# A change to a kernel

A Trainium2 kernel in Tile. Each change is traced through the code before it is run; then its result is given, and at the end why.

## The inputs

From the reference program:

~~~python
D_MODEL = 1024
BATCH = 1
SEQ = 512
DEPTH = 1
MLA_HEADS = 8
MLA_Q_RANK = 384
MLA_KV_RANK = 256
MLA_NOPE_DIM = 64
MLA_ROPE_DIM = 32
MLA_V_DIM = 64
MLA_QK_DIM = MLA_NOPE_DIM + MLA_ROPE_DIM
FOX_HEADS = 8
FOX_HEAD_DIM = 64
FOX_WIDTH = FOX_HEADS * FOX_HEAD_DIM
MIX_WIDTH = MLA_HEADS * MLA_V_DIM + FOX_WIDTH
ROPE_THETA = 10000.0
BLOCK_Q = 128
IN_SPLITS = (MLA_Q_RANK, MLA_KV_RANK, MLA_ROPE_DIM, FOX_WIDTH, FOX_WIDTH, FOX_WIDTH, FOX_HEADS)
IN_WIDTH = sum(IN_SPLITS)
PEER_HEADS = 8
N_KEYS = 128
N_EXPERTS = N_KEYS * N_KEYS
PEER_QDIM = 256
PEER_HALF = PEER_QDIM // 2
PEER_TOPK = 16
PEER_CHUNK = 64
EPS = 1e-6
kernel_name = "hybrid_mla_fox_peer_adaln_layer"
_drawn_inputs = setup_inputs
def setup_inputs(seed: int = 0) -> dict:
    key = jax.random.key(seed)
    ks = jax.random.split(key, 24)
    f32 = jnp.float32
    D = D_MODEL
    def nrm(k, shape, scale):
        return jax.random.normal(k, shape, f32) * scale
    def gain(k, n):
        return 1.0 + 0.02 * jax.random.normal(k, (n,), f32)
    x = jax.random.normal(ks[0], (BATCH, SEQ, D), f32)
    c = jax.random.normal(ks[1], (BATCH, D), f32)
    offset = jax.random.randint(ks[2], (BATCH, 1), 0, 1024, dtype=jnp.int32)
    positions = (offset + jnp.arange(SEQ, dtype=jnp.int32)[None, :]).astype(jnp.int32)
    return {
        "x": x,
        "c": c,
        "positions": positions,
        "w_ada": nrm(ks[3], (D, 6 * D), 0.5 * D ** -0.5),
        "b_ada": nrm(ks[4], (6 * D,), 0.01),
        "norm1_g": gain(ks[5], D),
        "w_in": nrm(ks[6], (D, IN_WIDTH), D ** -0.5),
        "mla_qa_g": gain(ks[7], MLA_Q_RANK),
        "mla_kva_g": gain(ks[8], MLA_KV_RANK),
        "w_uq": nrm(ks[9], (MLA_Q_RANK, MLA_HEADS * MLA_QK_DIM), MLA_Q_RANK ** -0.5),
        "w_ukv": nrm(ks[10], (MLA_KV_RANK, MLA_HEADS * (MLA_NOPE_DIM + MLA_V_DIM)), MLA_KV_RANK ** -0.5),
        "mla_q_g": gain(ks[11], MLA_QK_DIM),
        "mla_k_g": gain(ks[12], MLA_QK_DIM),
        "fox_q_g": gain(ks[13], FOX_HEAD_DIM),
        "fox_k_g": gain(ks[14], FOX_HEAD_DIM),
        "b_f": 2.0 + 0.5 * jax.random.normal(ks[15], (FOX_HEADS,), f32),
        "w_o": nrm(ks[16], (MIX_WIDTH, D), MIX_WIDTH ** -0.5),
        "norm2_g": gain(ks[17], D),
        "w_pq": nrm(ks[18], (D, PEER_HEADS * PEER_QDIM), D ** -0.5),
        "sub_keys": nrm(ks[19], (PEER_HEADS, 2, N_KEYS, PEER_HALF), PEER_HALF ** -0.5),
        "peer_u": nrm(ks[20], (N_EXPERTS, D), D ** -0.5),
        "peer_v": nrm(ks[21], (N_EXPERTS, D), PEER_HEADS ** -0.5),
    }
def setup_inputs(seed=0):
    import zlib
    import numpy as np
    out = dict(_drawn_inputs(seed))
    spreads = {}
    factors = {'b_ada': 5.929,
     'norm1_g': 8.0,
     'mla_qa_g': 8.0,
     'mla_kva_g': 8.0,
     'mla_q_g': 8.0,
     'mla_k_g': 8.0,
     'fox_q_g': 8.0,
     'fox_k_g': 8.0,
     'b_f': 4.512,
     'norm2_g': 6.703}
    for name, (base, spread) in spreads.items():
        noise = np.random.default_rng([zlib.crc32(name.encode()), seed]).standard_normal(out[name].shape)
        drawn = base * np.exp(spread * noise) if base else spread * noise
        out[name] = __import__('jax').numpy.asarray(drawn.astype(out[name].dtype))
    for name, factor in factors.items():
        out[name] = (out[name] * factor).astype(out[name].dtype)
    return out
~~~

## The kernel

This version passes the check below. Parts that the changes do not touch are left out, as marked.

~~~python
import math
from contextlib import ExitStack
import numpy as np
import concourse.bass as bass
import concourse.bacc as bacc
import concourse.tile as tile
from concourse import mybir
from concourse.bass_utils import run_bass_kernel_spmd
F32 = mybir.dt.float32
F32R = mybir.dt.float32r
F16 = mybir.dt.float16
I32 = mybir.dt.int32
U16 = mybir.dt.uint16
AF = mybir.ActivationFunctionType
OP = mybir.AluOpType
AX = mybir.AxisListType
PSUM = bass.MemoryType.PSUM
P = 128
S = 512
D = 1024
KD = D // P
NT = S // P
H = 8
QR, KVR, ND, RD, VD = 384, 256, 64, 32, 64
QK = ND + RD
FD = 64
EPS = 1e-6
NK = 128
TOPK = 16
NE = NK * NK
PAIRS = [(a, b) for a in range(TOPK) for b in range(TOPK) if (a + 1) * (b + 1) <= TOPK]
NP = len(PAIRS)
BIG = 1e30
SPARSE = 3
DENSE = [0, 1, 2]
ND_T = len(DENSE) * P
GT = 16
NG = ND_T // GT
GI = 8
GSCALE = 4096.0
OT = 8
AHEAD = 10
def pair_runs():
    runs, col, a = [], 0, 0
    while a < TOPK:
        nb = TOPK // (a + 1)
        a2 = a
        while a2 < TOPK and TOPK // (a2 + 1) == nb:
            a2 += 1
        runs.append((col, a, a2 - a, nb))
        col += (a2 - a) * nb
        a = a2
    return runs
def pipe(tasks, lag=1):
    live, tasks, n = [], iter(tasks), 0
    while True:
        t = next(tasks, None)
        if t is not None:
            live.append((n, t))
        elif not live:
            return
        for s, g in reversed(live):
            if (n - s) % lag == 0 and next(g, live) is live:
                live = [x for x in live if x[1] is not g]
        n += 1
        yield
class Layer:
    def __init__(self, ctx, tc, I, out):
        self.tc, self.nc, self.I, self.out = tc, tc.nc, I, out
        pool = lambda name, bufs=1, **k: ctx.enter_context(tc.tile_pool(name=name, bufs=bufs, **k))
        self.cp = pool("cp")
        self.w8p = pool("w8", 6)
        self.k4p = pool("k4", 23)
        self.k3p = pool("k3", 6)
        self.k2p = pool("k2", 7)
        self.wk = pool("wk", 2)
        self.ps = pool("ps", 8, space=PSUM)
        self.dr = pool("dr", 1, space=bass.MemoryType.DRAM)
    def bank(self, shape=(P, 512), name="bank"):
        return self.ps.tile(list(shape), F32, name=name, tag="bank")
    def k4(self, shape, name, dt=F32):
        return self.k4p.tile(list(shape), dt, name=name, tag="k4")
    def k3(self, shape, name, dt=F32):
        return self.k3p.tile(list(shape), dt, name=name, tag="k3")
    def k2(self, shape, name, dt=F32):
        return self.k2p.tile(list(shape), dt, name=name, tag="k2")
    def w8(self, shape, name, dt=F32):
        return self.w8p.tile(list(shape), dt, name=name, tag="w")
    def sm(self, shape, name, dt=F32, bufs=None):
        return self.wk.tile(list(shape), dt, name=name, tag=name, **({"bufs": bufs} if bufs else {}))
    def rsqrt(self, out, ss, n, inv):
        g = self.nc.gpsimd
        t = self.sm([P, 16], "rst", bufs=4)[:, :n]
        g.tensor_scalar(t, ss, inv, EPS, op0=OP.mult, op1=OP.add)
        g.tensor_tensor(out=out, in0=t, in1=self.mhalf[:, :n], op=OP.pow)
    def transposes(self, srcs, evac, rows=P):
        for j0 in range(0, len(srcs), 4):
            n = min(4, len(srcs) - j0)
            pb = self.bank()
            for j in range(n):
                self.nc.tensor.transpose(pb[:rows, j * P:(j + 1) * P], srcs[j0 + j], self.ident)
            evac(j0, n, pb[:rows, :n * P].rearrange("p (n t) -> p n t", n=n))
    def ecopy(self, dst, src, i=0):
        if i % 2:
            self.nc.vector.tensor_copy(dst, src)
        else:
            self.nc.scalar.copy(dst, src)
    def into(self, dst, i=0):
        return lambda j, n, p: self.ecopy(dst[:, j:j + n, :], p, i + j // 4)
    def scaled(self, dst, a, b=None):
        def f(j, n, p):
            for q in range(n):
                d, s, x = dst[:, j + q, :], p[:, q, :], j + q
                if x % 2:
                    if b is None:
                        self.nc.vector.tensor_scalar(d, s, a[:, x:x + 1], None, op0=OP.mult)
                    else:
                        self.nc.vector.tensor_scalar(d, s, a[:, x:x + 1], b[:, x:x + 1], op0=OP.mult, op1=OP.add)
                else:
                    self.nc.scalar.activation(d, s, AF.Identity, scale=a[:, x:x + 1],
                                              bias=0.0 if b is None else b[:, x:x + 1])
        return f
    def mm(self, pb, lhs, rhs, kd):
        for k in range(kd):
            self.nc.tensor.matmul(pb, lhs(k), rhs(k), start=(k == 0), stop=(k == kd - 1))
    def setup(self):
        nc, cp, I = self.nc, self.cp, self.I
        v = nc.vector
        self.csb = cp.tile([P, KD], F32, name="csb")
        nc.sync.dma_start(self.csb, I["c"])
        self.cols = cp.tile([P, 6 * KD], F32, name="cols")
        nc.sync.dma_start(self.cols, I["cols"])
        nc.scalar.activation(self.csb, self.csb, AF.Silu)
        self.x = [None] * NT
        self.mods = {}
        self.mhalf = cp.tile([P, 16], F32, name="mhalf")
        v.memset(self.mhalf, -0.5)
        jp = self.k4([P, P], "jp")
        nc.gpsimd.iota(jp, pattern=[[1, P]], base=0, channel_multiplier=-1, allow_small_or_imprecise_dtypes=True)
        self.ident = cp.tile([P, P], F32, name="ident")
        v.tensor_scalar(self.ident, jp, 0.0, None, op0=OP.is_equal)
        self.tri = cp.tile([P, P], F32, name="tri")
        v.tensor_scalar(self.tri, jp, 0.0, None, op0=OP.is_ge)
        self.ones = cp.tile([P, P], F32, name="ones")
        v.memset(self.ones, 1.0)
        self.mask = cp.tile([P, S], F32, name="mask")
        v.memset(self.mask, 0.0)
        v.tensor_scalar(self.mask[:, S - P:], jp, 0.0, BIG, op0=OP.is_gt, op1=OP.mult)
        self.io = cp.tile([P, P], F32, name="io")
        nc.gpsimd.iota(self.io, pattern=[[1, P]], base=0, channel_multiplier=0, allow_small_or_imprecise_dtypes=True)
        self.io16 = cp.tile([P, NK, OT], F16, name="io16")
        v.tensor_copy(self.io16, self.io[:, :, None].to_broadcast([P, NK, OT]))
        self.qcol_a = cp.tile([QK, 1], F32, name="qcol_a")
        self.qcol_b = cp.tile([FD + 2, 1], F32, name="qcol_b")
        g = cp.tile([ND, 4], F32, name="gcols")
        nc.sync.dma_start(g, I["gcols"])
        v.memset(self.qcol_a, -QK ** -0.5)
        v.memset(self.qcol_b, 1.0)
        v.memset(self.qcol_b[FD:FD + 1], -1.0)
        v.scalar_tensor_tensor(out=self.qcol_a[:ND], in0=g[:, 0:1], scalar=-QK ** -0.5, in1=g[:, 1:2],
                               op0=OP.mult, op1=OP.mult)
        v.scalar_tensor_tensor(out=self.qcol_b[:FD], in0=g[:, 2:3], scalar=-FD ** -0.5, in1=g[:, 3:4],
                               op0=OP.mult, op1=OP.mult)
        self.latg = cp.tile([P, 5], F32, name="latg")
        nc.sync.dma_start(self.latg, I["lat_g"])
        self.bf = cp.tile([P, H], F32, name="bf")
        nc.sync.dma_start(self.bf, I["b_f"].to_broadcast([P, H]))
        self.logf = [cp.tile([P, H], F32, name=f"logf{i}") for i in range(NT)]
        self.rope_tables()
    def rope_tables(self):
        nc, cp, I = self.nc, self.cp, self.I
        v = nc.vector
        hf = RD // 2
        n = NT * hf
        pos = cp.tile([P, NT], I32, name="pos")
        nc.sync.dma_start(pos, I["pos"])
        frq = cp.tile([P, hf], F32, name="frq")
        nc.sync.dma_start(frq, I["inv_freq"].to_broadcast([P, hf]))
        rg = self.k3([P, 2 * RD], "rg")
        nc.sync.dma_start(rg, I["rope_g"].to_broadcast([P, 2 * RD]))
        posf = cp.tile([P, NT], F32, name="posf")
        v.tensor_copy(posf, pos)
        work = self.k3([P, 5, n], "ropework")
        r, kf, rc, sn, cs = (work[:, j] for j in range(5))
        for i in range(NT):
            v.tensor_scalar(r[:, i * hf:(i + 1) * hf], frq, posf[:, i:i + 1], None, op0=OP.mult)
        magic = 1.5 * 2.0 ** 23
        v.tensor_scalar(kf, r, 1.0 / (2.0 * math.pi), magic, op0=OP.mult, op1=OP.add)
        v.tensor_scalar(kf, kf, magic, None, op0=OP.subtract)
        left = 2.0 * math.pi
        for _ in range(3):
            m, e = math.frexp(left)
            part = math.floor(m * 256) / 256 * 2.0 ** e
            left -= part
            v.scalar_tensor_tensor(out=r, in0=kf, scalar=-part, in1=r, op0=OP.mult, op1=OP.add)
        v.scalar_tensor_tensor(out=r, in0=kf, scalar=-float(np.float32(left)), in1=r, op0=OP.mult, op1=OP.add)
        top = 3.1415925
        v.tensor_scalar(rc, r, math.pi / 2, -2.0 * math.pi, op0=OP.is_gt, op1=OP.mult)
        v.scalar_tensor_tensor(out=rc, in0=r, scalar=math.pi / 2, in1=rc, op0=OP.add, op1=OP.add)
        for src, dst in ((r, sn), (rc, cs)):
            v.tensor_scalar(src, src, -top, top, op0=OP.max, op1=OP.min)
            nc.scalar.activation(dst, src, AF.Sin)
        sn, cs = (t.rearrange("p (a b) -> p a b", a=NT) for t in (sn, cs))
        self.rope = {}
        for j, name in enumerate("qk"):
            g1 = rg[:, j * RD:j * RD + hf][:, None, :].to_broadcast([P, NT, hf])
            g2 = rg[:, j * RD + hf:(j + 1) * RD][:, None, :].to_broadcast([P, NT, hf])
            c = cp.tile([P, NT, RD], F32, name="rc_" + name)
            s = cp.tile([P, NT, RD], F32, name="rs_" + name)
            v.tensor_tensor(out=c[:, :, :hf], in0=cs, in1=g1, op=OP.mult)
            v.tensor_tensor(out=c[:, :, hf:], in0=cs, in1=g2, op=OP.mult)
            v.scalar_tensor_tensor(out=s[:, :, :hf], in0=sn, scalar=-1.0, in1=g2, op0=OP.mult, op1=OP.mult)
            v.tensor_tensor(out=s[:, :, hf:], in0=sn, in1=g1, op=OP.mult)
            self.rope[name] = (c, s)
    def load(self, out, in_):
        with self.tc.issue_after(self.last_load.ins):
            self.nc.sync.dma_start(out, in_)
    def wload(self, src):
        kd, n = src.shape[1:]
        step = min(4, 2048 // n)
        parts = []
        for k in range(0, kd, step):
            w = self.w8([P, min(step, kd - k), n], "w")
            self.last_load = self.nc.sync.dma_start(w, src[:, k:min(kd, k + step), :])
            parts.append(w)
        return lambda k: parts[k // step][:, k % step, :]
    def mod_sums(self, w, n=KD):
        v = self.nc.vector
        acc = self.k3([P, 512], "macc")
        v.tensor_scalar(acc, w(0), self.csb[:, 0:1], None, op0=OP.mult)
        for k in range(1, n):
            v.scalar_tensor_tensor(out=acc, in0=w(k), scalar=self.csb[:, k:k + 1], in1=acc, op0=OP.mult, op1=OP.add)
        return acc
    def mod_cols(self, j, name, bias, gain=None, n=KD):
        nc = self.nc
        t = self.mods[name] = self.mods.get(name) or self.cp.tile([P, KD], F32, name=name)
        for half in range(2):
            w = self.wload(self.I["w_ada"][j, half])
            acc = self.mod_sums(w, n)
            yield
            pb = self.bank()
            cs = slice(half * 4, half * 4 + 4)
            for q in range(4):
                qs = slice(q * P, (q + 1) * P)
                for k in range(n, KD):
                    nc.tensor.matmul(pb[:, q:q + 1], w(k)[:, qs], self.csb[:, k:k + 1], start=(k == n), stop=False)
                nc.tensor.matmul(pb[:, q:q + 1], acc[:, qs], self.ones[:, 0:1], start=(n == KD), stop=True)
            nc.vector.tensor_tensor(out=t[:, cs], in0=pb[:, :4], in1=self.cols[:, bias * KD:][:, cs], op=OP.add)
            if gain is not None:
                nc.vector.scalar_tensor_tensor(out=t[:, cs], in0=t[:, cs], scalar=1.0,
                                               in1=self.cols[:, gain * KD:][:, cs], op0=OP.add, op1=OP.mult)
    def mod_row(self, j, name, row):
        nc = self.nc
        t = self.k4([P, D], name)
        self.mods[name] = t
        for half in range(2):
            c = slice(half * 512, (half + 1) * 512)
            b = self.k3([P, 512], name + "b")
            acc = self.mod_sums(self.wload(self.I["w_ada"][j, half]))
            self.load(b, self.I["rows"][row:row + 1, c].to_broadcast([P, 512]))
            yield
            pb = self.bank()
            nc.tensor.matmul(pb, self.ones, acc, start=True, stop=True)
            nc.vector.tensor_tensor(out=t[:, c], in0=pb, in1=b, op=OP.add)
    def normed_T(self, dst, x, a, b):
        nc = self.nc
        h = self.k4([P, D], "xn")
        ss, rstd = self.sm([P, 1], "nss"), self.sm([P, 1], "nrs")
        nc.scalar.activation(h, x, AF.Square, accum_out=ss)
        self.rsqrt(rstd, ss, 1, 1.0 / D)
        nc.vector.tensor_scalar(h, x, rstd, None, op0=OP.mult)
        yield
        self.transposes([h[:, k * P:(k + 1) * P] for k in range(KD)], self.scaled(dst, a, b))
    def weights(self, name, src=None):
        if name not in self.wt:
            self.wt[name] = self.wload(self.I[name] if src is None else src)
        return self.wt[name]
    def hidden(self, i, T):
        T["hT"] = self.k4([P, KD, P], "hT")
        x = self.k4([P, D], "x")
        if i < 2:
            self.nc.sync.dma_start(x, self.I["x"][i * P:(i + 1) * P, :])
        else:
            self.load(x, self.I["x"][i * P:(i + 1) * P, :])
        yield from self.normed_T(T["hT"], x, self.mods["a1"], self.mods["b1"])
    def latent_q(self, i, T):
        nc, v = self.nc, self.nc.vector
        w = self.weights("w_c0")
        pq = self.bank()
        self.mm(pq[:, :QR], lambda k: T["hT"][:, k, :], lambda k: w(k), KD)
        T["cl"] = cl = self.k3([P, QR + KVR], "cl")
        T["ssl"] = ss = self.sm([P, 3], "ssl", bufs=NT)
        rs = self.sm([P, 1], "rslq")
        nc.scalar.activation(cl[:, :QR], pq[:, :QR], AF.Square, accum_out=ss[:, 0:1], scale=QR ** -0.5)
        self.rsqrt(rs, ss[:, 0:1], 1, 1.0)
        v.tensor_scalar(cl[:, :QR], pq[:, :QR], rs, None, op0=OP.mult)
        yield
    def latent_k(self, i, T):
        nc, v = self.nc, self.nc.vector
        n1 = KVR + RD + H
        w = self.weights("w_c1")
        pk = self.bank()
# ... lines 303 to 339 left out
    def mla_tile(self, i, T):
# ... lines 341 to 344 left out
        HQ = H // 2
# ... lines 346 to 368 left out
        hf = RD // 2
# ... lines 370 to 388 left out
        self.head_transposes(T["Qa"], qa, QK, self.qcol_a)
    def head_transposes(self, dst, src, rows, gain):
        def ev(j, n, p):
            if gain is None:
                self.nc.vector.tensor_copy(dst[:, j:j + n, :], p)
            else:
                self.nc.scalar.activation(dst[:, j:j + n, :], p, AF.Identity, scale=gain)
        self.transposes([src[:, h, :] for h in range(H)], ev, rows)
# ... lines 397 to 414 left out
    def fox_v(self, i, T):
        w = self.weights("w_fv")
        pb = self.bank()
        self.mm(pb, lambda k: T["hT"][:, k, :], lambda k: w(k), KD)
        self.nc.scalar.copy(T["V"][:, 1].rearrange("p h d -> p (h d)"), pb)
        yield
    def head(self, i, T, g, h):
        nc, v = self.nc, self.nc.vector
        n = (i + 1) * P
        Q, K = (("Qa", "Ka"), ("Qb", "Kb"))[g]
        A = T[i].setdefault("att", {})
# ... lines 426 to 462 left out
    def heads(self, i, T):
        return [self.head(i, T, g, h) for g in range(2) for h in range(H)]
    def out_proj(self, i, T, half):
        nc = self.nc
        if half == 0:
# ... lines 468 to 474 left out
        nc.vector.tensor_tensor(out=t, in0=pb, in1=self.mods["g1"][:, cs], op=OP.mult)
        nc.gpsimd.tensor_tensor(out=self.x[i][:, cs], in0=self.x[i][:, cs], in1=t, op=OP.add)
        if half == 1:
            nc.sync.dma_start(self.xd[i], self.x[i])
        yield
    def queries(self, group, T, c):
        nc = self.nc
        n = len(group) * P
        G = T[group[0]]
# ... lines 484 to 495 left out
        for a in range(len(group)):
            pb = self.bank()
            for j in range(4):
                nc.tensor.matmul(pb[:, j * NK:(j + 1) * NK], qT[:, j, a * P:(a + 1) * P], keys[:, j, :],
                                 start=True, stop=True)
            i = group[a]
            sc = T[i]["sc", c] = self.k2([P, 4, NK], "sc")
            nc.scalar.copy(sc.rearrange("p a b -> p (a b)"), pb)
    def best(self, i, T, c):
        if c == 0:
            T["tv"] = self.sm([P, H, 2, TOPK], "tv", bufs=2)
            T["ti"] = self.sm([P, H, 2, TOPK], "ti", U16, bufs=2)
        for j in range(4):
            s2 = self.sm([P, NK], "sc2", bufs=1)
            h, z = 2 * c + j // 2, j % 2
            self.top16(T["sc", c][:, j, :], s2, T["tv"][:, h, z], T["ti"][:, h, z])
    def choose(self, i, T):
        ids, gate = (self.cp.tile([P, H, TOPK], dt, name=x + str(i)) for x, dt in (("ids", I32), ("gate", F32)))
        for hh in range(2):
            hs = slice(4 * hh, 4 * hh + 4)
            yield from self.select(T["tv"][:, hs], T["ti"][:, hs], ids[:, hs], gate[:, hs])
        self.chosen[i] = tuple(t.rearrange("p h k -> p (h k)") for t in (ids, gate))
    def hidden2(self, i, group, T):
        nc = self.nc
# ... lines 520 to 522 left out
        hT, a = T[group[0]]["h2T"], group.index(i)
        yield from self.normed_T(full, self.x[i], self.mods["a2"], self.mods["b2"])
        for q in range(2):
            nc.gpsimd.tensor_copy(hT[q][:, :, a * P:(a + 1) * P], full[:, q * 4:(q + 1) * 4, :])
        if i == SPARSE:
            self.h2 = self.k4([P, KD, P], "h2")
            self.transposes([full[:, k, :] for k in range(KD)], self.into(self.h2))
        else:
            nc.sync.dma_start(self.hd[i], full)
    def dense_h2(self):
        nc = self.nc
        self.hhi, self.hlo = ([self.k4([P, 2, ND_T], x, F32R) for _ in range(4)] for x in ("hhi", "hlo"))
        for i in DENSE:
            h = self.k4([P, KD, P], "h2r")
            nc.sync.dma_start(h, self.hd[i])
            t = DENSE.index(i) * P
            for q in range(4):
                hi, lo, src = self.hhi[q][:, :, t:t + P], self.hlo[q][:, :, t:t + P], h[:, 2 * q:2 * q + 2]
                nc.scalar.copy(hi, src)
                nc.vector.tensor_tensor(out=lo, in0=src, in1=hi, op=OP.subtract)
    def top16(self, src, scratch, vals, idx):
        v = self.nc.vector
        v.max(out=vals[:, :8], in_=src)
        v.max_index(out=idx[:, :8], in_max=vals[:, :8], in_values=src)
        v.match_replace(out=scratch, in_to_replace=vals[:, :8], in_values=src, imm_value=-3e38)
        v.max(out=vals[:, 8:], in_=scratch)
        v.max_index(out=idx[:, 8:], in_max=vals[:, 8:], in_values=scratch)
    def select(self, tv, ti, ids, gate):
        nc = self.nc
        v, g = nc.vector, nc.gpsimd
        R = 4
        t1 = self.sm([P, R, 2, TOPK], "tif")
        v.tensor_copy(t1.rearrange("p r z k -> p (r z k)"), ti.rearrange("p h z k -> p (h z k)"))
        v.tensor_scalar(t1[:, :, 0, :], t1[:, :, 0, :], float(NK), None, op0=OP.mult)
        cand, cid = self.sm([P, R, NP], "cand"), self.sm([P, R, NP], "cid")
        for eng, src, dst in ((v, tv, cand), (g, t1, cid)):
            for col, a, na, nb in pair_runs():
                for q in range(1 if nb == 1 else na):
                    n = na if nb == 1 else nb
                    i0 = src[:, :, 0, a:a + n] if nb == 1 else src[:, :, 0, a + q:a + q + 1].to_broadcast([P, R, n])
                    i1 = src[:, :, 1, 0:1].to_broadcast([P, R, n]) if nb == 1 else src[:, :, 1, :n]
                    c0 = col + q * n
                    eng.tensor_tensor(out=dst[:, :, c0:c0 + n], in0=i0, in1=i1, op=OP.add)
        yield
        ts, tp = self.sm([P, R, TOPK], "ts"), self.sm([P, R, TOPK], "tp", U16)
# ... lines 568 to 573 left out
        gs, tg = self.sm([P, R], "gs"), self.sm([P, R, TOPK], "tg")
        g.tensor_tensor(out=tg, in0=ts, in1=ts[:, :, 0:1].to_broadcast([P, R, TOPK]), op=OP.subtract)
        nc.scalar.activation(tg, tg, AF.Exp)
        for r in range(R):
# ... lines 578 to 580 left out
            yield
        v.tensor_copy(ids, idf)
        v.tensor_reduce(out=gs, in_=tg, axis=AX.X, op=OP.add)
        v.reciprocal(gs, gs)
        g.tensor_tensor(out=gate, in0=tg, in1=gs[:, :, None].to_broadcast([P, R, TOPK]), op=OP.mult)
    def gate_matrix(self, i, ids, gate):
        nc = self.nc
        v = nc.vector
        e = self.k3([P, 3, P], "e")
        ei = self.sm([P, 2, P], "ei", I32, bufs=1)
        v.tensor_scalar(ei[:, 0], ids, 7, None, op0=OP.logical_shift_right)
        v.tensor_scalar(ei[:, 1], ids, NK - 1, None, op0=OP.bitwise_and)
        v.tensor_copy(e[:, :2], ei)
        nc.scalar.activation(e[:, 2], gate, AF.Copy, scale=GSCALE)
        eT = self.k3([P, 3, P], "eT")
        pb = self.bank()
# ... lines 597 to 601 left out
        v.tensor_copy(e16[:, :3], eT[:, :3])
        v.tensor_tensor(out=e16[:, 3], in0=eT[:, 2], in1=e16[:, 2], op=OP.subtract)
        g16 = lambda t: t.rearrange("p (j t) -> p j t", t=OT)
        for c in range(P // GT):
            st = self.w8([P, NK, GT], "gst")
            for q in range(0, GT, OT):
                o12, hl = (self.k4([P, 2, NK, OT], x, F16) for x in ("o12", "ohl"))
                bc = lambda z: e16[:, z, c * GT + q:c * GT + q + OT][:, None, :].to_broadcast([P, NK, OT])
                v.tensor_tensor(out=o12[:, 0], in0=self.io16, in1=bc(0), op=OP.is_equal)
                v.tensor_tensor(out=o12[:, 1], in0=self.io16, in1=bc(1), op=OP.is_equal)
                v.tensor_tensor(out=hl[:, 0], in0=o12[:, 0], in1=bc(2), op=OP.mult)
                nc.gpsimd.tensor_tensor(out=hl[:, 1], in0=o12[:, 0], in1=bc(3), op=OP.mult)
                for t4 in range(0, OT, 4):
                    pb = self.bank()
                    for t in range(4):
                        for z in range(2):
                            nc.tensor.matmul(pb[:, t * P:(t + 1) * P], o12[:, 1, :, t4 + t], hl[:, z, :, t4 + t],
                                             start=(z == 0), stop=(z == 1))
                    nc.scalar.activation(st[:, :, q + t4:q + t4 + 4].rearrange("p i t -> p t i"),
                                         pb.rearrange("p (t i) -> p t i", t=4), AF.Copy, scale=1.0 / GSCALE)
                yield
            g = t0 // GT + c
            nc.sync.dma_start(self.G[:, :, g].rearrange("b j i t -> j b i t"), st.rearrange("j (b i) t -> j b i t", i=GI))
    def gather(self, table, ids, k):
        t = self.k4([P, D], "gat")
        self.nc.gpsimd.indirect_dma_start(out=t, out_offset=None, in_=self.I[table],
                                          in_offset=bass.IndirectOffsetOnAxis(ap=ids[:, k:k + 1], axis=0))
        return t
    def sparse_steps(self, ids, gate):
        nc = self.nc
        v = nc.vector
        n = H * TOPK
        a = self.cp.tile([P, n], F32, name="sact")
        w = self.cp.tile([P, n], F32, name="swgt")
        self.y = self.k4([P, D], "y")
        scr = self.k3([P, D], "scr", mybir.dt.bfloat16)
        h2 = self.h2.rearrange("p k t -> p (k t)")
        for b in range(0, n + TOPK, TOPK):
            for q in range(TOPK):
                if b < n:
                    k = b + q
                    u = self.gather("peer_u", ids, k)
                    v.tensor_tensor_reduce(out=scr, in0=u, in1=h2, op0=OP.mult, op1=OP.add, scale=1.0, scalar=0.0,
                                           accum_out=a[:, k:k + 1])
                    yield
                if b:
                    k = b - TOPK + q
                    t = self.gather("peer_v", ids, k)
                    if k == 0:
                        v.tensor_scalar(self.y, t, w[:, 0:1], None, op0=OP.mult)
                    else:
                        v.scalar_tensor_tensor(out=self.y, in0=t, scalar=w[:, k:k + 1], in1=self.y,
                                               op0=OP.mult, op1=OP.add)
                    yield
            if b < n:
                s = slice(b, b + TOPK)
                nc.scalar.activation(w[:, s], a[:, s], AF.Gelu_apprx_tanh)
                v.tensor_tensor(out=w[:, s], in0=w[:, s], in1=gate[:, s], op=OP.mult)
    def split(self, src, name):
        nc = self.nc
        hi, lo = self.k4(src.shape, name + "hi", F32R), self.k4(src.shape, name + "lo", F32R)
        nc.scalar.copy(hi, src)
        nc.vector.tensor_tensor(out=lo, in0=src, in1=hi, op=OP.subtract)
        return hi, lo
    def dense(self):
        self.ge = {}
        self.acc = None
        self.dense_h2()
        for b in range(AHEAD):
            self.dense_u(b)
            yield
        u = AHEAD
        for b in range(NK):
            self.dense_v(b)
            if u < NK and u < b + 3:
                self.dense_u(u)
                u += 1
            yield
    def dense_u(self, b):
        nc, I = self.nc, self.I
        pe = nc.tensor
        ut = self.k4([P, KD, P], "ut")
        self.load(ut, I["peer_uT"][b])
        uh, ul = self.split(ut, "u")
        pa = self.bank()
        A = pa[:, :ND_T]
        for k in range(KD):
            hh, hl = self.hhi[k // 2][:, k % 2, :], self.hlo[k // 2][:, k % 2, :]
            pe.matmul(A, uh[:, k, :], hh, start=(k == 0), stop=False)
            pe.matmul(A, uh[:, k, :], hl, start=False, stop=False)
            pe.matmul(A, ul[:, k, :], hh, start=False, stop=(k == KD - 1))
        if b < AHEAD:
            if b % 5 == 0:
                self.geb = self.w8([P, 5, ND_T], "ge5")
            self.ge[b] = self.geb[:, b % 5]
        else:
            if b % 2 == AHEAD % 2:
                self.geb = self.k3([P, 2, ND_T], "ge")
            self.ge[b] = self.geb[:, (b - AHEAD) % 2]
        nc.scalar.activation(self.ge[b], A, AF.Gelu_apprx_tanh)
    def dense_v(self, b):
        nc, I = self.nc, self.I
        if b % GI == 0:
            self.gt = [self.w8([P, NG // 2, GI, GT], "gt") for _ in range(2)]
            for z in range(2):
                nc.sync.dma_start(self.gt[z], self.G[b // GI, :, z * (NG // 2):(z + 1) * (NG // 2)])
        vt = self.k4([P, D], "vt")
        self.load(vt, I["peer_v"][b * P:(b + 1) * P, :])
        vh, vl = self.split(vt, "v")
        w = self.ge.pop(b)
        grp = lambda t: t.rearrange("p (z g t) -> p z g t", z=2, t=GT)
        for z in range(2):
            nc.vector.tensor_tensor(out=grp(w)[:, z], in0=grp(w)[:, z], in1=self.gt[z][:, :, b % GI, :], op=OP.mult)
        whl = self.k3([P, 2, ND_T], "whl", F32R)
        wh, wl = whl[:, 0], whl[:, 1]
        nc.scalar.copy(wh, w)
        nc.vector.tensor_tensor(out=wl, in0=w, in1=wh, op=OP.subtract)
        if self.acc is None:
            self.acc = [[self.bank(name="acc") for _ in range(2)] for _ in DENSE]
        for t in range(len(DENSE)):
            ts = slice(t * P, (t + 1) * P)
            for w, v in ((wh, vh), (wh, vl), (wl, vh)):
                for half in range(2):
                    nc.tensor.matmul(self.acc[t][half], w[:, ts], v[:, half * 512:(half + 1) * 512],
                                     start=(b == 0 and w is wh and v is vh), stop=(b == NK - 1 and w is wl))
    def finish(self, i, parts, g2):
        nc = self.nc
        y, x = self.k4([P, D], "fy"), self.k4([P, D], "fx")
        nc.sync.dma_start(x, self.xd[i])
        for half, p in enumerate(parts):
            cs = slice(half * 512, (half + 1) * 512)
            nc.vector.tensor_tensor(out=y[:, cs], in0=p, in1=g2[:, cs], op=OP.mult)
            nc.gpsimd.tensor_tensor(out=y[:, cs], in0=y[:, cs], in1=x[:, cs], op=OP.add)
        nc.sync.dma_start(self.out[i * P:(i + 1) * P, :], y)
    def build(self):
        nc = self.nc
        self.setup()
        T = [{} for _ in range(NT)]
        self.hd = {i: self.dr.tile([P, KD, P], F32, name=f"hd{i}") for i in DENSE}
        self.G = self.dr.tile([NK // GI, P, NG, GI, GT], F32, name="G")
        self.g2d = self.dr.tile([1, D], F32, name="g2d")
        self.xd = [self.dr.tile([P, D], F32, name=f"xd{i}") for i in range(NT)]
        self.chosen = {}
        def run(g):
            for _ in g:
                pass
        def base(group):
            self.wt = {}
            each = lambda f, *a: [f(i, T[i], *a) for i in group]
            return (each(self.latent_q) + each(self.latent_k) + each(self.fox_qk, 0) + each(self.mla_tile)
                    + each(self.fox_qk, 1) + each(self.fox_v))
        def hiddens(group):
            return [self.hidden(i, T[i]) for i in group]
        def outs(group):
            return [self.out_proj(i, T[i], half) for half in range(2) for i in group]
        def seconds(group):
            return [self.hidden2(i, group, T) for i in group]
        def scores(group):
            for i in range(4):
                yield self.queries(group, T, i)
        def gates(group):
            yield from self.choose(group, T)
            for i in group:
                if i in DENSE:
                    yield from self.gate_matrix(i, *self.chosen[i])
        def weave(main, fill, n):
            for _ in main:
                for _ in range(n):
                    next(fill, None)
            run(fill)
        def seq(*gs):
            for g in gs:
                yield from g
        def weave(main, fill, n, skip=0):
            for m, _ in enumerate(main):
                if m >= skip:
                    for _ in range(n):
                        next(fill, None)
            run(fill)
        def spread(g, n):
            for _ in g:
                for _ in range(n):
                    yield
        def tops(i):
            for c in range(4):
                self.best(i, T[i], c)
                yield
        def gates(i):
            yield from self.choose(i, T[i])
            if i in DENSE:
                yield from self.gate_matrix(i, *self.chosen[i])
        def spill():
            nc.sync.dma_start(self.g2d, self.mods["g2"][0:1, :])
            yield
        h0, h1 = hiddens([0, 1])
        self.mods["a1"], self.mods["b1"] = (self.cp.tile([P, KD], F32, name=x) for x in ("a1", "b1"))
        run(self.mod_cols(0, "b1", 0, n=4))
        next(h0)
        next(h1)
        run(self.mod_cols(1, "a1", 1, 4, n=4))
        run(h0)
        run(h1)
        weave(seq(pipe(base([0, 1]), 2), pipe(self.heads(0, T) + self.heads(1, T), 2)),
              seq(self.mod_row(2, "g1", 0), self.mod_cols(3, "b2", 2), self.mod_cols(4, "a2", 3, 5),
                  self.mod_row(5, "g2", 1), spill()), 1)
        self.wt = {}
        run(pipe(outs([0, 1]) + seconds([0, 1]), 2))
        weave(seq(*scores([0, 1])), spread(pipe([tops(0), tops(1)]), 4), 1, 6)
        run(pipe(hiddens([2, 3]), 1))
        fill = seq(gates(0), gates(1))
        weave(seq(pipe(base([2, 3]), 2), pipe(self.heads(2, T) + self.heads(3, T), 2)), fill, 1)
        self.wt = {}
        run(pipe(outs([2, 3]) + seconds([2, 3]), 2))
        weave(seq(*scores([2, 3])), spread(tops(2), 4), 1, 6)
        run(seq(gates(2), tops(3), gates(3)))
        dense = self.dense()
        sparse = self.sparse_steps(*self.chosen[SPARSE])
        n = 0
        for _ in dense:
            n += 1
            if n > AHEAD:
                for _ in range(2):
                    next(sparse, None)
        run(sparse)
        g2 = self.k4([P, D], "g2r")
        nc.sync.dma_start(g2, self.g2d.to_broadcast([P, D]))
        self.finish(SPARSE, [self.y[:, :512], self.y[:, 512:]], g2)
        for t, i in enumerate(DENSE):
            self.finish(i, self.acc[t], g2)
def layout(x, c, positions, w_ada, b_ada, norm1_g, w_in, mla_qa_g, mla_kva_g, w_uq, w_ukv, mla_q_g, mla_k_g,
           fox_q_g, fox_k_g, b_f, w_o, norm2_g, w_pq, sub_keys, peer_u, peer_v):
    A = np.ascontiguousarray
    a = lambda t: np.asarray(t)
    kp = lambda w: A(a(w).reshape(-1, P, w.shape[-1]).transpose(1, 0, 2))
    w_in = a(w_in)
    b = np.cumsum([0, QR, KVR, RD, H * FD, H * FD, H * FD, H])
    part = [w_in[:, b[j]:b[j + 1]] for j in range(7)]
    cols = lambda w, n: A(a(w).reshape(KD, P, -1, n).transpose(2, 1, 0, 3))
    kv = a(w_ukv).reshape(KVR, H, 2, ND).transpose(0, 2, 1, 3).reshape(KVR, 2 * H * ND)
    ba = a(b_ada).reshape(6, D)
    return {
        "x": A(a(x).reshape(S, D)),
        "c": A(a(c).reshape(KD, P).T),
        "pos": A(a(positions).astype(np.int32, copy=False).reshape(NT, P).T),
        "cols": A(np.concatenate([ba[0], ba[1], ba[3], ba[4], a(norm1_g), a(norm2_g)]).reshape(-1, P).T),
        "rows": A(ba[[2, 5]]),
        "w_ada": A(a(w_ada).reshape(KD, P, 6, 2, 512).transpose(2, 3, 1, 0, 4)),
        "w_c0": kp(part[0]),
        "w_c1": kp(np.concatenate([part[1], part[2], part[6]], axis=1)),
        "w_fq": kp(part[3]), "w_fk": kp(part[4]), "w_fv": kp(part[5]),
        "lat_g": A(np.concatenate([a(mla_qa_g), a(mla_kva_g)]).reshape(5, P).T),
        "w_uq": kp(a(w_uq)), "w_ukv": kp(kv),
        "gcols": A(np.stack([a(mla_q_g)[:ND], a(mla_k_g)[:ND], a(fox_q_g), a(fox_k_g)], axis=1)),
        "rope_g": A(np.concatenate([a(mla_q_g)[ND:], a(mla_k_g)[ND:]]).reshape(1, -1)),
        "inv_freq": (10000.0 ** (-np.arange(0, RD, 2, dtype=np.float32) / RD)).astype(np.float32).reshape(1, -1),
        "b_f": A(a(b_f).reshape(1, -1)),
        "w_o": cols(w_o, 512), "w_pq": cols(w_pq, 512),
        "keys": A(a(sub_keys).reshape(4, 4, NK, P).transpose(0, 3, 1, 2)),
        "peer_u": A(a(peer_u)), "peer_v": A(a(peer_v)),
        "peer_uT": A(a(peer_u).reshape(NK, NK, KD, P).transpose(0, 3, 2, 1)),
    }
def kernel(**inputs):
    arrays = layout(**inputs)
    nc = bacc.Bacc("TRN2", target_bir_lowering=False, num_devices=1)
    I = {n: nc.dram_tensor("in_" + n, v.shape, mybir.dt.from_np(v.dtype), kind="ExternalInput").ap()
         for n, v in arrays.items()}
    out = nc.dram_tensor("out_0", (S, D), F32, kind="ExternalOutput").ap()
    with tile.TileContext(nc) as tc, ExitStack() as ctx:
        Layer(ctx, tc, I, out).build()
    r = run_bass_kernel_spmd(nc, [{"in_" + n: v for n, v in arrays.items()}], core_ids=[0])
    return r.results[0]["out_0"].reshape(1, S, D)
~~~

## The check

Each version is built for the chip and then run in the instruction-level simulator with its race detector on. The run must end, and the outputs must be finite and agree with the reference within bounds. A version can fail by a data race, a semaphore race, a deadlock, NaN or inf, wrong values, a read of memory that it has not written, or a refusal by the build. The simulator fills memory that was never written with NaN and refuses most reads of bytes that still belong to an earlier tile. Tile gives a tile its slot at its first write; tiles of one tag take their slots in the order in which the code first writes them, while other ready work may be reordered; a deadlock over slots is found when the kernel is built. The race detector takes semaphore waits and drains, with what follows from them, as order. Queue order serves between TensorE's matmuls and transposes, except in the row-tile case below; on another engine it does not order a compute instruction's write after an earlier compute instruction's read, whatever the distance. It also counts as data races, when nothing orders them, two engines on one PSUM bank and 32-partition quadrant, reads included; two matmuls from different row tiles of one tiling mode into one bank and quadrant; and two Pool instructions in which different Q7 cores both read or both write the same 16 partitions, the cores being counted from each operand's start partition. A wait on an engine's compute instruction covers its earlier compute instructions. Most reads of SBUF or PSUM bytes last written under another tensor's name are refused, padding included.

## Change 1, to the kernel above

~~~diff
--- before.py
+++ after.py
@@ -39,7 +39,7 @@
 GI = 8
 GSCALE = 4096.0
 OT = 8
-AHEAD = 10
+AHEAD = 15
 def pair_runs():
     runs, col, a = [], 0, 0
     while a < TOPK:
@@ -129,7 +129,7 @@
         self.csb = cp.tile([P, KD], F32, name="csb")
         nc.sync.dma_start(self.csb, I["c"])
         self.cols = cp.tile([P, 6 * KD], F32, name="cols")
-        nc.sync.dma_start(self.cols, I["cols"])
+        nc.scalar.dma_start(self.cols, I["cols"])
         nc.scalar.activation(self.csb, self.csb, AF.Silu)
         self.x = [None] * NT
         self.mods = {}
@@ -153,7 +153,7 @@
         self.qcol_a = cp.tile([QK, 1], F32, name="qcol_a")
         self.qcol_b = cp.tile([FD + 2, 1], F32, name="qcol_b")
         g = cp.tile([ND, 4], F32, name="gcols")
-        nc.sync.dma_start(g, I["gcols"])
+        nc.scalar.dma_start(g, I["gcols"])
         v.memset(self.qcol_a, -QK ** -0.5)
         v.memset(self.qcol_b, 1.0)
         v.memset(self.qcol_b[FD:FD + 1], -1.0)
@@ -162,9 +162,9 @@
         v.scalar_tensor_tensor(out=self.qcol_b[:FD], in0=g[:, 2:3], scalar=-FD ** -0.5, in1=g[:, 3:4],
                                op0=OP.mult, op1=OP.mult)
         self.latg = cp.tile([P, 5], F32, name="latg")
-        nc.sync.dma_start(self.latg, I["lat_g"])
+        nc.scalar.dma_start(self.latg, I["lat_g"])
         self.bf = cp.tile([P, H], F32, name="bf")
-        nc.sync.dma_start(self.bf, I["b_f"].to_broadcast([P, H]))
+        nc.scalar.dma_start(self.bf, I["b_f"].to_broadcast([P, H]))
         self.logf = [cp.tile([P, H], F32, name=f"logf{i}") for i in range(NT)]
         self.rope_tables()
     def rope_tables(self):
@@ -173,11 +173,11 @@
         hf = RD // 2
         n = NT * hf
         pos = cp.tile([P, NT], I32, name="pos")
-        nc.sync.dma_start(pos, I["pos"])
+        nc.scalar.dma_start(pos, I["pos"])
         frq = cp.tile([P, hf], F32, name="frq")
-        nc.sync.dma_start(frq, I["inv_freq"].to_broadcast([P, hf]))
+        nc.scalar.dma_start(frq, I["inv_freq"].to_broadcast([P, hf]))
         rg = self.k3([P, 2 * RD], "rg")
-        nc.sync.dma_start(rg, I["rope_g"].to_broadcast([P, 2 * RD]))
+        nc.scalar.dma_start(rg, I["rope_g"].to_broadcast([P, 2 * RD]))
         posf = cp.tile([P, NT], F32, name="posf")
         v.tensor_copy(posf, pos)
         work = self.k3([P, 5, n], "ropework")
@@ -231,10 +231,10 @@
         for k in range(1, n):
             v.scalar_tensor_tensor(out=acc, in0=w(k), scalar=self.csb[:, k:k + 1], in1=acc, op0=OP.mult, op1=OP.add)
         return acc
-    def mod_cols(self, j, name, bias, gain=None, n=KD):
-        nc = self.nc
-        t = self.mods[name] = self.mods.get(name) or self.cp.tile([P, KD], F32, name=name)
-        for half in range(2):
+    def mod_cols(self, j, name, bias, gain=None, n=KD, halves=(0, 1)):
+        nc = self.nc
+        t = self.mods[name]
+        for half in halves:
             w = self.wload(self.I["w_ada"][j, half])
             acc = self.mod_sums(w, n)
             yield
@@ -539,7 +539,7 @@
             for q in range(4):
                 hi, lo, src = self.hhi[q][:, :, t:t + P], self.hlo[q][:, :, t:t + P], h[:, 2 * q:2 * q + 2]
                 nc.scalar.copy(hi, src)
-                nc.vector.tensor_tensor(out=lo, in0=src, in1=hi, op=OP.subtract)
+                nc.gpsimd.tensor_tensor(out=lo, in0=src, in1=hi, op=OP.subtract)
     def top16(self, src, scratch, vals, idx):
         v = self.nc.vector
         v.max(out=vals[:, :8], in_=src)
@@ -627,10 +627,11 @@
         self.nc.gpsimd.indirect_dma_start(out=t, out_offset=None, in_=self.I[table],
                                           in_offset=bass.IndirectOffsetOnAxis(ap=ids[:, k:k + 1], axis=0))
         return t
-    def sparse_steps(self, ids, gate):
+    def sparse_steps(self, i):
         nc = self.nc
         v = nc.vector
         n = H * TOPK
+        ids, gate = self.chosen[i]
         a = self.cp.tile([P, n], F32, name="sact")
         w = self.cp.tile([P, n], F32, name="swgt")
         self.y = self.k4([P, D], "y")
@@ -657,20 +658,20 @@
                 s = slice(b, b + TOPK)
                 nc.scalar.activation(w[:, s], a[:, s], AF.Gelu_apprx_tanh)
                 v.tensor_tensor(out=w[:, s], in0=w[:, s], in1=gate[:, s], op=OP.mult)
-    def split(self, src, name):
+    def split(self, src, name, eng):
         nc = self.nc
         hi, lo = self.k4(src.shape, name + "hi", F32R), self.k4(src.shape, name + "lo", F32R)
         nc.scalar.copy(hi, src)
-        nc.vector.tensor_tensor(out=lo, in0=src, in1=hi, op=OP.subtract)
+        eng.tensor_tensor(out=lo, in0=src, in1=hi, op=OP.subtract)
         return hi, lo
     def dense(self):
         self.ge = {}
         self.acc = None
         self.dense_h2()
+        u = AHEAD
         for b in range(AHEAD):
             self.dense_u(b)
             yield
-        u = AHEAD
         for b in range(NK):
             self.dense_v(b)
             if u < NK and u < b + 3:
@@ -682,7 +683,7 @@
         pe = nc.tensor
         ut = self.k4([P, KD, P], "ut")
         self.load(ut, I["peer_uT"][b])
-        uh, ul = self.split(ut, "u")
+        uh, ul = self.split(ut, "u", nc.gpsimd if b < AHEAD else nc.vector)
         pa = self.bank()
         A = pa[:, :ND_T]
         for k in range(KD):
@@ -707,7 +708,7 @@
                 nc.sync.dma_start(self.gt[z], self.G[b // GI, :, z * (NG // 2):(z + 1) * (NG // 2)])
         vt = self.k4([P, D], "vt")
         self.load(vt, I["peer_v"][b * P:(b + 1) * P, :])
-        vh, vl = self.split(vt, "v")
+        vh, vl = self.split(vt, "v", nc.vector)
         w = self.ge.pop(b)
         grp = lambda t: t.rearrange("p (z g t) -> p z g t", z=2, t=GT)
         for z in range(2):
@@ -772,12 +773,13 @@
         def seq(*gs):
             for g in gs:
                 yield from g
-        def weave(main, fill, n, skip=0):
+        def weave(main, fill, n, skip=0, every=1, rest=True):
             for m, _ in enumerate(main):
-                if m >= skip:
+                if m >= skip and (m - skip) % every == 0:
                     for _ in range(n):
                         next(fill, None)
-            run(fill)
+            if rest:
+                run(fill)
         def spread(g, n):
             for _ in g:
                 for _ in range(n):
@@ -794,16 +796,13 @@
             nc.sync.dma_start(self.g2d, self.mods["g2"][0:1, :])
             yield
         h0, h1 = hiddens([0, 1])
-        self.mods["a1"], self.mods["b1"] = (self.cp.tile([P, KD], F32, name=x) for x in ("a1", "b1"))
-        run(self.mod_cols(0, "b1", 0, n=4))
-        next(h0)
-        next(h1)
-        run(self.mod_cols(1, "a1", 1, 4, n=4))
-        run(h0)
-        run(h1)
+        for x in ("a1", "b1", "a2", "b2"):
+            self.mods[x] = self.cp.tile([P, KD], F32, name=x)
+        run(pipe([self.mod_cols(0, "b1", 0, None, 6, (0,)), self.mod_cols(1, "a1", 1, 4, 6, (0,)), h0, h1,
+                  self.mod_cols(0, "b1", 0, None, 6, (1,)), self.mod_cols(1, "a1", 1, 4, 6, (1,))], 1))
         weave(seq(pipe(base([0, 1]), 2), pipe(self.heads(0, T) + self.heads(1, T), 2)),
-              seq(self.mod_row(2, "g1", 0), self.mod_cols(3, "b2", 2), self.mod_cols(4, "a2", 3, 5),
-                  self.mod_row(5, "g2", 1), spill()), 1)
+              spread(seq(self.mod_row(2, "g1", 0), self.mod_cols(3, "b2", 2), self.mod_cols(4, "a2", 3, 5),
+                  self.mod_row(5, "g2", 1), spill()), 2), 1)
         self.wt = {}
         run(pipe(outs([0, 1]) + seconds([0, 1]), 2))
         weave(seq(*scores([0, 1])), spread(pipe([tops(0), tops(1)]), 4), 1, 6)
@@ -813,15 +812,12 @@
         self.wt = {}
         run(pipe(outs([2, 3]) + seconds([2, 3]), 2))
         weave(seq(*scores([2, 3])), spread(tops(2), 4), 1, 6)
-        run(seq(gates(2), tops(3), gates(3)))
         dense = self.dense()
-        sparse = self.sparse_steps(*self.chosen[SPARSE])
-        n = 0
+        weave(gates(2), dense, 1, 0, 2, False)
+        sparse = seq(tops(3), gates(3), self.sparse_steps(SPARSE))
         for _ in dense:
-            n += 1
-            if n > AHEAD:
-                for _ in range(2):
-                    next(sparse, None)
+            for _ in range(2):
+                next(sparse, None)
         run(sparse)
         g2 = self.k4([P, D], "g2r")
         nc.sync.dma_start(g2, self.g2d.to_broadcast([P, D]))
~~~

### Trace

1. The diff, in order.
- `AHEAD` 10 → 15: touches the `ge5` tiles (tag "w"), the `ge` tiles (k3) and the start of `dense_v`.
- In `setup` and `rope_tables`, seven small loads move from `nc.sync` to `nc.scalar`: `cols`, `gcols`, `latg`, `bf`, `pos`, `frq`, `rg`.
- `mod_cols` gains `halves` and takes its tile from `self.mods[name]`.
- `dense_h2`: the subtraction goes to gpsimd.
- `sparse_steps(i)` looks up `self.chosen[i]` itself.
- `split` takes an engine; gpsimd serves `dense_u` for b < 15. `u = AHEAD` moves up.
- `weave` gains `every` and `rest`.
- Prologue: four cp tiles are made, then one `pipe` runs the half-tasks with `h0, h1` in the middle, n=6.
- The first fill is wrapped in `spread(..., 2)`.
- Tail: `gates(2)` is woven with `dense`; `tops(3)`, `gates(3)` and the sparse steps run beside the rest of `dense`.

2. Are the moved loads legal? They are DRAM to SBUF from the ACT queue, with no cast. The Trainium skill's DMA page lists ACT as an HWDGE issuer for plain transfers. Tile adds the waits before `v.tensor_copy(posf, pos)` and the other readers. Closed.

3. `ge` bookkeeping. For b = 0..14, `b % 5 == 0` makes ge5 tiles at 0, 5, 10: three w8 slots of [P,5,384] fp32 = 7680 bytes, under the 8192 of `gt`. At b = 15, `15 % 2 == 15 % 2` makes a `ge` tile with index 0; b = 16 uses index 1; b = 17 makes the next. The last, b = 127, is odd, so it makes a tile and uses index 0. In `dense`, `u < b + 3` first holds at b = 13 (15 < 16), so `ge[15]` exists two trips before `dense_v(15)` pops it. Closed.

4. Can w8 run out of its six slots? At `dense_v(0)`: three ge5 and two gt, five in all. At b = 8 two new gt are wanted: the first ge5 (blocks 0-4) is finished, and the old gt pair ends with b = 7. During `gates(2)` up to three ge5 leave three slots for `gst`, each released by its store. Closed.

5. Does `dense_v` read `self.G` before `gates(2)` has written it? `choose` gives five visible yields per `select`, ten in all. `gate_matrix` is partly left out; its printed loop gives 8 × 2 = 16. So m runs 0..25 and `dense` advances at m = 0, 2, .., 24: 13 steps, below the 15 of `dense_u`. The first `dense_v` is written after `gates(2)` ends. Closed on the printed lines.

6. k4, 23 slots: hhi and hlo 8, `h2` 1, `y` 1, then `ut/uhi/ulo` 3, `vt/vhi/vlo` 3, `o12/ohl` 2, and `gat` rotating. The persistent ones are 10, and the others release as they go. No cycle shows.

7. gpsimd subtractions: `ut`, `uh`, `ul`, `h`, `hi`, `lo` are all SBUF, so the PSUM ban is not touched. `sparse_steps` reads `self.chosen[3]` at its first `next`, after `gates(3)` in the same `seq`, so the key exists. Closed.

8. `mod_cols` with n=6: `w(6)`, `w(7)` come from the second part, `parts[1][:, 2:4]`. The matmul at k = 6 has start, k = 7 none, and the `acc` one stop. Four q groups share a bank, one after another. The Trainium skill's PSUM page says a later start clears bits, not data, so the finished columns stay. Closed.

9. The prologue pipe, lag 1, run by hand. Each half-task takes two `next` calls: load and `mod_sums`, then the matmuls and the write of `t[:, cs]`. `hidden` also takes two: up to the `yield` in `normed_T`, then the transposes with `self.scaled(dst, a, b)`.
- n=0: b1 half 0, step 1.
- n=1: a1 half 0, step 1; b1 half 0, step 2, writes `b1[:, 0:4]`.
- n=2: h0 step 1; a1 half 0 step 2, writes `a1[:, 0:4]`.
- n=3: h1 step 1; h0 step 2.
- n=4: b1 half 1 step 1; h1 step 2.
- n=5: a1 half 1 step 1; b1 half 1 step 2, writes `b1[:, 4:8]`.
- n=6: a1 half 1 step 2, writes `a1[:, 4:8]`.

10. What does h0 step 2 read at n=3? `transposes` gets eight sources, so j0 = 0 and j0 = 4. In the second evac x = j + q runs 4..7. For x = 4 the line is `activation(d, s, AF.Identity, scale=a[:, 4:5], bias=b[:, 4:5])`, and for x = 5 `tensor_scalar(d, s, a[:, 5:6], b[:, 5:6], ...)`. Has anything written `a1[:, 4:8]` or `b1[:, 4:8]` by then? The tiles come from cp with no memset, and `cs = slice(half * 4, half * 4 + 4)` with half 0 covers 0..3 only.

11. Could reordering rescue it? Tile builds dependencies from the order in which the code writes instructions. The half-1 writes come later, so they are writes after reads and are held behind h0's and h1's reads. The old code ran both halves of b1 and a1 before `run(h0)`; that order is what has gone. Columns 4..7 of both tiles are therefore read never written, on every schedule, for row tiles 0 and 1.

12. Remaining: `spread(..., 2)` holds the `mod_row` k3 tiles `acc` and `b` across one more main step. The k3 users in the left-out lines of `mla_tile`, `fox_qk` and `head` cannot be counted. With n = KD no `w` is used after the yield, so w8 is not held. `a2` and `b2` now exist before `mod_cols(3)` and `mod_cols(4)` look them up. With `rest` true the fill is finished before `outs`.

13. Weighing. No build refusal or slot cycle appears in the printed lines. The read in step 10 is certain and comes very early in the run. The bytes are fresh NaN fill used as scale and bias, which would spread through `hT` into everything. The first fault met should be the read of unwritten columns of `a1` and `b1`, with NaN as its consequence.

Verdict before the run: it reads memory that it has not written, or goes out of bounds (chance of passing: 3 in 100).

### Result

The version read memory that it had not written, or went out of bounds.

~~~text
RuntimeError: Attempt to read data for sbuf tensor b1_164 (id: 35) accessed memory that's uninitialized
~~~

## Trying a fix

Step 10 found it: `b1_164` is the `b1` tile, read as `bias=b[:, x:x + 1]` before its half-1 columns exist. The repair must order both half-1 writes before `h0` and `h1` evacuate; moving those tasks last in the pipe suffices. `a2` and `b2` use both halves.

~~~diff
--- before.py
+++ after.py
@@ -799,6 +799,6 @@
         for x in ("a1", "b1", "a2", "b2"):
             self.mods[x] = self.cp.tile([P, KD], F32, name=x)
-        run(pipe([self.mod_cols(0, "b1", 0, None, 6, (0,)), self.mod_cols(1, "a1", 1, 4, 6, (0,)), h0, h1,
-                  self.mod_cols(0, "b1", 0, None, 6, (1,)), self.mod_cols(1, "a1", 1, 4, 6, (1,))], 1))
+        run(pipe([self.mod_cols(0, "b1", 0, None, 6, (0,)), self.mod_cols(1, "a1", 1, 4, 6, (0,)),
+                  self.mod_cols(0, "b1", 0, None, 6, (1,)), self.mod_cols(1, "a1", 1, 4, 6, (1,)), h0, h1], 1))
         weave(seq(pipe(base([0, 1]), 2), pipe(self.heads(0, T) + self.heads(1, T), 2)),
               spread(seq(self.mod_row(2, "g1", 0), self.mod_cols(3, "b2", 2), self.mod_cols(4, "a2", 3, 5),
~~~

`b1` half 1 ends at n=3 and `a1` half 1 at n=4; `h0` evacuates at n=5 and `h1` at n=6, so all eight columns are written first. Three half-tasks in flight need six w8 slots, exactly the pool, and the first pair is released before the fourth asks. The remaining risk is a hidden fault in the rewoven tail or in k3 slots used by left-out lines; a pass is more likely. Chance of passing: 80 in 100.

The patched version passed the check.

The pass confirms the repair in the simulator; it was not run on a chip. The patch cures the fault, and the change's hunks ran only together. It puts the first steps of `h0` and `h1` behind those of the half-1 tasks, although only their second steps had to wait. "Three half-tasks in flight" is false: `pipe` holds at most two between their steps, and their four weight tiles fit the six w8 slots.

## Why change 1 failed

The check's own rule decides: a version can fail by a read of memory that it has not written, and here the read of `b1` as an activation's bias does. Tile takes its dependencies from the order in which the code writes accesses, so a later write cannot feed an earlier read. Before the change, both `run(self.mod_cols(...))` calls stood ahead of `run(h0)`. By the code, a chip would scale and shift half of the hidden columns of row tiles 0 and 1 by stale bytes (not run).

The trace in hindsight. Steps 9 to 11 decided the case, and they hold. A recount gives the same values: 13 `dense` steps on the printed yields, first `u` at b = 13, half-1 writes at n=5 and n=6. One number in step 3 is false: a `gt` tile, [P, 12, 8, 16] fp32, is 6144 bytes, not 8192. The 8192 bytes are those of `gst` and the [P, 4, 512] weight tiles of the same tag, so ge5 at 7680 still fits its slot. Steps 5 and 12 rested partly on left-out lines of `select`, `gate_matrix`, `mla_tile`, `fox_qk` and `head`. The patched version keeps `AHEAD = 15`, the gpsimd subtractions, `spread(..., 2)` and the woven tail, so those doubts are settled for this check.

To carry over. When a producer is split into parts and interleaved with its consumers, list the steps in the order in which the code writes them and compare the range written so far with the whole range that each consumer reads.
